# A change to a kernel

A Trainium2 kernel in raw Bass. Each change is traced through the code before it is run; then its result is given, and at the end why.

## The inputs

From the reference program:

~~~python
D_MODEL = 1024
BATCH = 1
SEQ = 512
DEPTH = 2
CTX_LEN = 256
GRID_W = 64
FOURIER_WIDTH = D_MODEL // 4
N_FOURIER_HEADS = 4
FOURIER_HEAD_DIM = FOURIER_WIDTH // N_FOURIER_HEADS
V_HEAD_DIM = 64
QK_NOPE_DIM = 64
QK_ROPE_DIM = 32
QK_HEAD_DIM = QK_NOPE_DIM + QK_ROPE_DIM
N_MLA_HEADS = (D_MODEL - FOURIER_WIDTH) // V_HEAD_DIM
MLA_WIDTH = N_MLA_HEADS * V_HEAD_DIM
Q_LORA_RANK = 384
KV_LORA_RANK = 128
MIX_WIDTH = FOURIER_WIDTH + MLA_WIDTH
IN_PROJ_WIDTH = FOURIER_WIDTH + Q_LORA_RANK + KV_LORA_RANK + QK_ROPE_DIM
D_FF = 2816
CONV_WIDTH = 3
ROPE_THETA = 10000.0
NORM_EPS = 1e-6
Q_BLOCK = 128
SOFTMAX_SCALE = QK_HEAD_DIM ** -0.5
N_MOD = 6
A_HEADS = 4
A_DK = 128
A_DV = 128
CONV_K = 4
B_HEADS = 4
B_DK = 128
B_DV = 128
CHUNK = 64
C_HEADS = 16
C_KV_HEADS = 4
C_GROUP = C_HEADS // C_KV_HEADS
C_HD = 64
WINDOW = 128
D_FF_2 = 4 * D_MODEL
PLE_DIM = 256
EPS = 1e-6
N_EVEN = (DEPTH + 1) // 2
N_ODD = DEPTH // 2
A_QK = A_HEADS * A_DK
A_V = A_HEADS * A_DV
def setup_inputs(seed=0):
    out = dict(first_inputs(seed))
    for name, value in second_inputs(seed + 1).items():
        if name != "x":
            out[name + "_2"] = value
    return out
def setup_inputs(seed=0):
    import zlib
    import numpy as np
    out = dict(_drawn_inputs(seed))
    spreads = {}
    factors = {'g_mix': 8.0,
     'b_fourier': 6.483,
     'g_q_a': 8.0,
     'g_kv_a': 8.0,
     'g_ffn': 4.046,
     'b_dw': 4.325,
     'i_bias_b_2': 200.0,
     'sinks_c_2': 2.7}
    for name, (base, spread) in spreads.items():
        noise = np.random.default_rng([zlib.crc32(name.encode()), seed]).standard_normal(out[name].shape)
        drawn = base * np.exp(spread * noise) if base else spread * noise
        out[name] = __import__('jax').numpy.asarray(drawn.astype(out[name].dtype))
    for name, factor in factors.items():
        out[name] = (out[name] * factor).astype(out[name].dtype)
    return out
~~~

## The kernel

This version passes the check below. Parts that the changes do not touch are left out, as marked.

~~~python
from contextlib import ExitStack, contextmanager
import numpy as np
import concourse.bass as bass
from concourse import mybir
from concourse.alu_op_type import AluOpType as ALU
ACT = mybir.ActivationFunctionType
F32 = mybir.dt.float32
I32 = mybir.dt.int32
AX = mybir.AxisListType.X
ds = bass.ds
P = 128
D = 1024
KT = D // P
NL, NC = 512, 256
W = NL + NC
EPS = 1e-6
# ... lines 17 to 37 left out
def vector_columns():
    at, n = {}, 0
    for name, cols in (
# ... lines 41 to 45 left out
        + [(f"gain{l}{i}", KT) for l in range(2) for i in range(4)]
# ... lines 47 to 54 left out
def shape_constants():
    parts = {}
    parts["ident"] = np.eye(P)
# ... lines 58 to 63 left out
    parts["cos1"] = np.tile(np.cos(ang), (8, 1))
    parts["sin1"] = np.tile(np.concatenate([-np.sin(ang), np.sin(ang)]), (4, 1))
# ... lines 66 to 68 left out
    parts["swap16"] = swap
# ... lines 70 to 75 left out
    parts["cb"] = cb
    for name, n in (("dft", NL), ("dftc", NC)):
        i = np.arange(n)
        w = 2 * np.pi * (np.outer(i, i) % n) / n
        for s, m in (("c", np.cos(w) / np.sqrt(n)), ("s", -np.sin(w) / np.sqrt(n))):
            parts[name + s] = m.reshape(n // P, P, n).transpose(1, 0, 2).reshape(P, -1)
    e, c = np.arange(P)[:, None], np.arange(P)[None, :]
    same = e // CHUNK == c // CHUNK
    parts["causal"] = (same & (e <= c)) * 1.0
    for lv in range(6):
        b = 1 << lv
        parts[f"lv{lv}"] = ((e // (2 * b) == c // (2 * b)) & (c % (2 * b) >= b) & (e % (2 * b) < b)) * 1.0
# ... lines 88 to 90 left out
    parts["sel"] = sel
    start = np.zeros((P, NL))
    start[:, ::CHUNK] = 1.0
    parts["keep"] = 1.0 - start
    parts["drop"] = start * -1e30
# ... lines 96 to 98 left out
    parts["swap32"] = sw
# ... lines 100 to 104 left out
    parts["window"] = m.reshape(WIN, -1)
    at, n = {}, 0
    for name, a in parts.items():
        at[name] = (n, a.shape[1])
        n += a.shape[1]
    return at, np.concatenate([np.asarray(a, np.float32) for a in parts.values()], 1)
# ... lines 111 to 135 left out
class Core:
    def __init__(self, nc, stack, total_units):
        self.nc = nc
        self.total = total_units
# ... lines 140 to 148 left out
        self.ONES = sb("ONES", P)
        self.ID = sb("ID", P)
        self.RS = sb("RS", W)
        self.MS = sb("MS", W)
        self.SQ = sb("SQ", 2 * W)
# ... lines 154 to 157 left out
        self.PS = stack.enter_context(nc.psum_tensor("PS", [P, 8 * 512], F32))
        sem = lambda name: stack.enter_context(nc.semaphore(name))
# ... lines 160 to 164 left out
        self.pool = [stack.enter_context(nc.semaphore(f"phase{i}")) for i in range(40)]
# ... lines 166 to 186 left out
    def bank(self, b, n=512, lo=0, p0=0, p1=P):
        return self.PS[p0:p1, 512 * b + lo:512 * b + lo + n]
    def x(self, k, lo=0, n=NL):
        return self.X[:, ds(k * W + lo, n)] if not isinstance(k, int) else self.X[:, k * W + lo:k * W + lo + n]
    def h(self, k, lo=0, n=NL):
# ... lines 192 to 195 left out
    def a(self, lo, n, p0=0, p1=P):
        if not isinstance(lo, int):
            return self.low[p0:p1, ds(lo, n)]
        if lo < self.border:
            assert lo + n <= self.border
            return self.low[p0:p1, lo:lo + n]
        return self.high[p0:p1, lo - self.border:lo - self.border + n]
@contextmanager
def phase(c, *names, **groups):
    wanted = [(name, None) for name in names] + list(groups.items())
    found, at = {}, 0
    for name, n in wanted:
        found[name] = c.pool[at] if n is None else c.pool[at:at + n]
        at += n or 1
    with c.nc.Block() as block:
        yield found, block
    c.nc.all_engine_barrier(sems_to_clear=range(c.pool[0].num, c.pool[-1].num + 1))
class Chain:
    def __init__(self, eng, sem):
        self.eng, self.sem, self.n = eng, sem, 0
    def __call__(self, ins):
        self.n += 1
        ins.then_inc(self.sem, 1)
        self.eng.wait_ge(self.sem, self.n)
# ... lines 220 to 236 left out
def start(c, args):
    with phase(c, "dma", "ones") as (s, block):
        @block.sync
        def _(sp):
# ... lines 241 to 243 left out
            sp.dma_start(c.ID[:], args["consts"][:, CAT["ident"][0]:CAT["ident"][0] + P]).then_inc(s["dma"], 16)
# ... lines 245 to 250 left out
        def _(act):
            for u in range(SLOTS):
                split_hi(c, act, u, u)
        @block.vector
        def _(dve):
            dve.memset(c.ONES[:], 1.0).then_inc(s["ones"], 1)
            dve.wait_ge(s["ones"], 1)
            for u in range(SLOTS):
                split_lo(c, dve, u, u)
def ada(c, args):
# ... lines 261 to 263 left out
    with phase(c, "silu", "summed", "row_out", "turned", "sums", "done", filled=ADA_SLOTS) as (s, block), \
# ... lines 265 to 267 left out
        def _(sp):
            for j in range(ADA_SLOTS):
                sp.dma_start(slot(j), args["w_ada"][j]).then_inc(s["filled"][j], 16)
            with sp.Fori(0, n // ADA_SLOTS - 1) as i:
                for j in range(ADA_SLOTS):
                    sp.wait_ge(s["done"], ADA_SLOTS * i + j + 1)
                    sp.dma_start(slot(j), args["w_ada"][ds(ADA_SLOTS * i + ADA_SLOTS + j, 1)]
                                 .rearrange("a p n -> p (a n)")).then_inc(s["filled"][j], 16)
        @block.scalar
        def _(act):
            act.activation(sc[:], c.vec("c", 0, 2 * KT), ACT.Silu).then_inc(s["silu"], 1)
            for g in range(DEPTH * groups):
                act.wait_ge(s["done"], KT * (g + 1))
                if g == groups:
                    act.wait_ge(s["turned"], 1)
                act.activation(rows[0:2, (g % groups) * UN:(g % groups + 1) * UN], c.PS[0:2, 1024 * (g % 2):1024 * (g % 2) + UN],
                               ACT.Copy).then_inc(s["row_out"], 1)
        @block.tensor
        def _(pe):
            pe.wait_ge(s["silu"], 1)
            for g in range(DEPTH * groups):
                if g >= 2:
                    pe.wait_ge(s["row_out"], g - 1)
                for k in range(KT):
# ... lines 292 to 295 left out
                    mm.then_inc(s["done"], 1)
                if g % groups == groups - 1:
                    pe.wait_ge(s["row_out"], g + 1)
                    l = g // groups
                    for m in range(tiles_l):
                        mm = pe.matmul(c.bank(4 + l, 2, 2 * m), rows[0:2, m * P:(m + 1) * P], c.ID[0:2, 0:2], start=True, stop=True)
                    mm.then_inc(s["turned"], 1)
        @block.vector
        def _(dve):
            for l in range(DEPTH):
                dve.wait_ge(s["turned"], l + 1)
                b = c.vec(f"b_ada{l}", 0, tiles_l).rearrange("p (m a) -> p m a", a=1).broadcast_to([P, tiles_l, 2])
                dve.tensor_tensor(c.MOD[:, l * 2 * tiles_l:(l + 1) * 2 * tiles_l].rearrange("p (m a) -> p m a", a=2),
                                  c.bank(4 + l, 2 * tiles_l).rearrange("p (m a) -> p m a", a=2),
                                  b, ALU.add).then_inc(s["sums"], 1)
def mod(c, l, part, k, cond):
    o = l * 2 * NMOD * KT
    j = o + 2 * (part * KT + k) + cond
# ... lines 314 to 320 stand in the diff
                if k >= 2:
# ... lines 322 to 328 stand in the diff
                    for q, lo, m in parts:
                        o = out(k, lo, m)
                        act.activation(o, o, ACT.Identity, bias=shift(k, q))
        @block.tensor
# ... lines 333 to 354 stand in the diff
def modulated_norm(c, l, g, part, n):
    conds = 2 if n > NL else 1
    def prep(dve, sem):
        i = 0
        for q in range(conds):
            o = l * 2 * NMOD * KT + 2 * (part + 1) * KT + q
            sc = c.MOD[:, o:o + 2 * KT - 1:2]
            a = c.AV[:, q * KT:(q + 1) * KT]
            dve.scalar_tensor_tensor(a, sc, 1.0, c.vec(g, 0, KT), ALU.add, ALU.mult).then_inc(sem, 1)
        dve.wait_ge(sem, conds)
    norm(c, c.x, c.h, KT, D, n, lambda k, q: c.AV[:, q * KT + k:q * KT + k + 1],
         lambda k, q: mod(c, l, part, k, q), prep)
def plain_norm(c, g, n=NL):
    norm(c, c.x, c.h, KT, D, n, lambda k, q: c.vec(g, k))
def linear(c, args, x, kt, n_tiles, n, scalar=None, vector=None, scalar2=None, vector2=None, extra=(), credit=None,
# ... lines 370 to 373 left out
    with phase(c, "x_hi", "x_lo", *extra, free=4, **groups) as (s, block):
        free = s["free"]
        def ahead(i, m, by):
            u = base + 4 * i + m + by
            if not isinstance(i, int):
                assert base + 4 * (turns - peel) + by <= c.total
            return u if not isinstance(i, int) or u < c.total else None
        @block.sync
        def _(sp):
            def turn(i):
                for m in range(4):
                    u = ahead(i, m, 4)
                    if u is not None:
                        sp.wait_ge(c.w_lo, base + 4 * i + m + 3)
                        src = args["stream"][u] if isinstance(u, int) else args["stream"][ds(u, 1)].rearrange("a p n -> p (a n)")
                        sp.dma_start(c.RING[:, (m % 2) * UN:(m % 2 + 1) * UN], src).then_inc(c.filled[m % 2], 16)
            loop(sp, turns, turn, peel)
# ... lines 391 to 410 left out
        def evacuator(eng, take, split, then):
            def turn(i):
                for m in range(4):
                    eng.wait_ge(c.units_done, base + 4 * i + m + 1)
                    if take is not None:
                        take(eng, i, m, c.PS[:, 1024 * m:1024 * m + n], s)
# ... lines 417 to 423 left out
        def _(act):
            if source is not None:
                for k in range(kt):
                    act.activation(xh[:, k * xw:k * xw + n], source(k, 0, n), ACT.Copy).then_inc(s["x_hi"], 1)
            evacuator(act, scalar, split_hi, scalar2)
        @block.vector
        def _(dve):
            if credit is not None:
                credit(dve, s)
            if source is not None:
                for k in range(kt):
                    dve.wait_ge(s["x_hi"], k + 1)
                    q = slice(k * xw, k * xw + n)
                    dve.tensor_tensor(xl[:, q], source(k, 0, n), xh[:, q].bitcast(F32), ALU.subtract).then_inc(s["x_lo"], 1)
            evacuator(dve, vector, split_lo, vector2)
    c.at += n_tiles
def residual(c, l, part, n):
    conds = [(0, 0, NL)] + ([(1, NL, NC)] if n > NL else [])
    def take(dve, i, m, acc, s):
        for q, lo, w in conds:
            x = c.x(4 * i + m, lo, w)
            ins = dve.scalar_tensor_tensor(x, acc[:, lo:lo + w], mod(c, l, part, 4 * i + m, q), x, ALU.mult, ALU.add)
        ins.then_inc(s["free"][m], 1)
    return take
def load(sp, sem, *pairs):
    for dst, src in pairs:
        sp.dma_start(dst, src).then_inc(sem, 16)
# ... lines 451 to 454 left out
def ffn_up(c, args, l, n, x, hidden, room, p0, tiles_p):
    parts = [(0, NL)] + ([(NL, NC)] if n > NL else [])
# ... lines 457 to 478 left out
    def vector(dve, i, m, acc, s):
        free = s["free"][m]
        dve.wait_ge(s["centre"], 4 * i + m + 1)
        for lo, w in parts:
            y = cv(m, lo + 1, w - 1)
            ins = dve.scalar_tensor_tensor(y, acc[:, lo:lo + w - 1], col("dw0_", i, m), y, ALU.mult, ALU.add)
        ins.then_inc(s["left"], 1)
        dve.wait_ge(s["left"], 4 * i + m + 1)
        for lo, w in parts:
            y = cv(m, lo, w - 1)
            ins = dve.scalar_tensor_tensor(y, acc[:, lo + 1:lo + w], col("dw2_", i, m), y, ALU.mult, ALU.add)
# ... lines 490 to 498 left out
            dve.tensor_tensor(place(hl, i, m), sg, place(hh, i, m).bitcast(F32), ALU.subtract).then_inc(s["lo"], 1)
    linear(c, args, x, KT, 2 * tiles_p, n, scalar, vector, scalar2, vector2, ("centre", "left", "gate", "product", "hi", "lo"),
           credit=lambda dve, s: dve.sem_inc(s["lo"], 2))
# ... lines 502 to 524 left out
def in_proj(c, args, l):
# ... lines 526 to 529 left out
    def scalar(act, i, m, acc, s):
        t = 4 * i + m
        n, rows = width(t), DROPE if t == 6 else P
        o = c.a(pr + t * W, n, 0, rows) if t < 7 else c.MS[:, 0:2]
        act.activation(o, c.PS[0:rows, 1024 * m:1024 * m + n], ACT.Copy).then_inc(s["free"][m], 1)
    with c.pair(W) as xp:
        linear(c, args, (c.h, xp), KT, 8, W, scalar, width=width)
def load_mixer(c, args, l):
    with phase(c, "dma") as (s, block):
        @block.sync
        def _(sp):
            load(sp, s["dma"],
                 (c.a(A1["WQ"], 3 * NHEAD * 96), args["wq"][l]), (c.a(A1["WKV"], 2 * NHEAD * 64), args["wkv"][l]),
                 (c.a(A1["WF"], 2 * FW), args["wf"][l]), (c.a(A1["COS"], NL), const(args, "cos1")),
                 (c.a(A1["SIN"], NL), const(args, "sin1")), (c.a(A1["SWAP"], P), const(args, "swap16")),
                 (c.a(A1["CB"], 2 * P), const(args, "cb")), (c.a(A1["DC"], 4 * NL), const(args, "dftc")),
                 (c.a(A1["DS"], 4 * NL), const(args, "dfts")), (c.a(A1["DCC"], 2 * NC), const(args, "dftcc")),
                 (c.a(A1["DSC"], 2 * NC), const(args, "dftcs")))
def fourier(c, args, l):
    pr, uv, ft = A1["PROJ"], A1["UV"], A1["FT"]
    parts = [(0, NL, "DC", "DS", 0)] + ([(NL, NC, "DCC", "DSC", 4)] if l == 0 else [])
    tt = 6 if l == 0 else 4
    with phase(c, "channels", "uv", "v", "v_out", "positions", "ft", "mixed", "h") as (s, block):
        @block.tensor
        def _(pe):
# ... lines 555 to 568 left out
            for q in range(2):
                for r, (lo, n, cs, sn, t0) in enumerate(parts):
# ... lines 571 to 577 left out
            for q in range(2):
                for r, (lo, n, *_) in enumerate(parts):
# ... lines 580 to 585 left out
        def _(act):
            for t in range(6):
                act.wait_ge(s["v"], t + 1)
                b = 6 if t % 2 == 0 else 0
                act.activation(c.a(A1["V"] + t * 768, 768), c.PS[:, 512 * b:512 * b + 768], ACT.Copy).then_inc(s["v_out"], 1)
            for q in range(2):
                act.wait_ge(s["mixed"], q + 1)
                b = (6, 0)[q]
                act.activation(c.h(q, 0, n), c.PS[:, 512 * b:512 * b + n], ACT.Identity,
                               bias=c.vec(f"b_four{l}", q)).then_inc(s["h"], 1)
        @block.vector
        def _(dve):
            for t in range(tt):
                dve.wait_ge(s["channels"], t + 1)
                dve.tensor_copy(c.a(uv + t * 4 * P, 4 * P), c.bank(t)).then_inc(s["uv"], 1)
            for q in range(2):
                dve.wait_ge(s["positions"], q + 1)
                dve.tensor_copy(c.a(ft + q * W, n), c.PS[:, 1024 * (q + 1):1024 * (q + 1) + n]).then_inc(s["ft"], 1)
def key_rope(c):
    pr, kt, t1 = A1["PROJ"] + 6 * W, A1["KTT"], A1["T1"]
    with phase(c, "swapped", "own", "rows") as (s, block):
        @block.tensor
        def _(pe):
            pe.matmul(c.bank(0, NL, p1=DROPE), c.a(A1["SWAP"], DROPE, 0, DROPE), c.a(pr, NL, 0, DROPE),
                      start=True, stop=True).then_inc(s["swapped"], 1)
        @block.vector
        def _(dve):
            link = Chain(dve, s["own"])
            dve.wait_ge(s["swapped"], 1)
            link(dve.tensor_tensor(c.a(t1, NL, 0, DROPE), c.bank(0, NL, p1=DROPE), c.a(A1["SIN"], NL, 0, DROPE), ALU.mult))
            link(dve.tensor_tensor(c.a(pr, NL, 0, DROPE), c.a(pr, NL, 0, DROPE), c.a(A1["COS"], NL, 0, DROPE), ALU.mult))
            link(dve.tensor_tensor(c.a(pr, NL, 0, DROPE), c.a(pr, NL, 0, DROPE), c.a(t1, NL, 0, DROPE), ALU.add))
            for h in range(4):
                dve.tensor_copy(c.a(kt + h * W, W, 64, 96), c.a(pr, W, 0, DROPE))
def heads_qk(c, l, g):
# ... lines 621 to 623 left out
    with phase(c, "q", "k", "r", "r_out", "swapped", "own", "out") as (s, block):
# ... lines 625 to 642 left out
        def _(act):
            act.wait_ge(s["r"], 1)
            act.activation(c.a(qr, nq), c.PS[:, 0:nq], ACT.Copy).then_inc(s["r_out"], 1)
            for j in range(2):
                act.wait_ge(s["k"], j + 1)
                b = (6, 2)[j]
                for p in range(2):
                    act.activation(c.a(kt + (2 * j + p) * W, W, 0, 64), c.PS[64 * p:64 * p + 64, 512 * b:512 * b + W], ACT.Copy)
        @block.vector
        def _(dve):
            link = Chain(dve, s["own"])
            for j in range(2):
                dve.wait_ge(s["q"], j + 1)
                for p in range(2):
                    b = 2 + 2 * j
                    ins = dve.tensor_copy(c.a(qt + (2 * j + p) * W, nq, 0, 64), c.PS[64 * p:64 * p + 64, 512 * b:512 * b + nq])
# ... lines 659 to 662 left out
            for h in range(4):
                r = slice(32 * h, 32 * h + 32)
                dve.tensor_tensor(c.a(qt + h * W, NL, 64, 96), c.a(qr, NL, 32 * h, 32 * h + 32),
                                  c.a(t1, NL, 32 * h, 32 * h + 32), ALU.add)
                if nq > NL:
                    dve.tensor_copy(c.a(qt + h * W + NL, NC, 64, 96), c.a(qr + NL, NC, 32 * h, 32 * h + 32))
def attention1(c, l, g):
# ... lines 670 to 691 left out
    with phase(c, "scores", "neg", "probs", "normed", "turned", "pt_a", "pt_v", "o", "o_out", "own") as (s, block):
        @block.tensor
        def _(pe):
# ... lines 695 to 703 left out
            def turn(a):
# ... lines 705 to 709 left out
                for k in range(n // P):
                    half = n // P // 2
                    out = c.bank(4 + (k >= half), P, (k % half) * P)
                    mm = pe.transpose(out, probs(a, k * P, P), c.ID[:])
# ... lines 714 to 738 left out
        def _(act):
            for a in range(len(steps) + 4):
                if a < len(steps):
# ... lines 742 to 745 left out
                    act.activation(probs(a, 0, n), c.PS[:, 1024 * (a % 2):1024 * (a % 2) + n], ACT.Exp,
                                   bias=c.a(NEG + a, 1), scale=SCALE1, accum_out=c.a(SUM + a, 1)).then_inc(s["probs"], 1)
                if 2 <= a < len(steps) + 2:
                    dst, src = turned_half(act, a - 2, 0)
                    act.activation(dst, src, ACT.Copy).then_inc(s["pt_a"], 1)
# ... lines 751 to 753 left out
        def _(dve):
            link = Chain(dve, s["own"])
            for a in range(len(steps) + 2):
                if a < len(steps):
                    h, i, k0, n = steps[a]
                    dve.wait_ge(s["scores"], a + 1)
                    link(dve.tensor_reduce(c.a(REC + 2 + a % 2, 1), c.PS[:, 1024 * (a % 2):1024 * (a % 2) + n], AX, ALU.max))
                    dve.tensor_scalar(c.a(NEG + a, 1), c.a(REC + 2 + a % 2, 1), -SCALE1, None, ALU.mult).then_inc(s["neg"], 1)
                if 1 <= a <= len(steps):
                    n = steps[a - 1][3]
                    dve.wait_ge(s["probs"], a)
                    link(dve.reciprocal(c.a(REC + a % 2, 1), c.a(SUM + a - 1, 1)))
                    dve.tensor_scalar(probs(a - 1, 0, n), probs(a - 1, 0, n), c.a(REC + a % 2, 1), None,
                                      ALU.mult).then_inc(s["normed"], 1)
                if a >= 2:
                    dst, src = turned_half(dve, a - 2, 1)
                    dve.tensor_copy(dst, src).then_inc(s["pt_v"], 1)
TW = NH2 * NL
A2 = {}
_at = 0
for _name, _n in (("OA", TW), ("OB", TW), ("ROWS", 9 * NL), ("COLS", 128), ("MASK", P), ("SMALL", 128),
                  ("SEL", NH2 * P), ("Q", TW), ("K", TW), ("V", TW), ("Z", TW), ("U", 0)):
# ... lines 776 to 782 stand in the diff
        A2[_name] = _at
        _at += _n
    assert _at <= 31000, _at
A2["END"] = _at
A2["T"], A2["LT"], A2["Y"], A2["FLOOR"] = A2["OB"], A2["OA"], A2["DEC"], A2["TT"]
A2["STATE"], A2["CV"] = A2["DEC"], A2["OA"]
BETA, GCUM, GREST, ACOL, KEXP, MROW, MTROW, IEXP, BCUM = range(9)
def row(c, r, n=NL, lo=0):
    return c.a(A2["ROWS"] + r * NL + lo, n, 0, NH2)
def by_chunk(ap):
    return ap.rearrange("p (n t) -> p n t", t=CHUNK)
def gate_rows(c, args):
    G, RT, R2 = A2["GATES"], A2["RT"], A2["RT2"]
    KEEP, DROP, SM = A2["KEEP"], A2["DROP"], A2["SMALL"]
    with phase(c, "dma", "gates", "act", "own") as (s, block):
        @block.sync
        def _(sp):
            load(sp, s["dma"], (c.a(G, KT * P), args["gates"]), (c.a(KEEP, NL), const(args, "keep")),
                 (c.a(DROP, NL), const(args, "drop")), (c.a(A2["SEL"], NH2 * P), const(args, "sel")),
                 (c.a(A2["MASK"], P), const(args, "causal")))
        @block.tensor
        def _(pe):
            pe.wait_ge(s["dma"], 80)
            for k in range(KT):
                mm = pe.matmul(c.bank(0), c.a(G + k * P, P), c.h(k), start=(k == 0), stop=(k == KT - 1))
            mm.then_inc(s["gates"], 1)
        rt = lambda r: c.a(RT + r * NL, NL, 0, NH2)
        r2 = lambda r: c.a(R2 + r * NL, NL, 0, NH2)
        both = lambda o: c.a(o, 2 * NL, 0, NH2)
        bias = lambda j: c.VEC[0:NH2, COL["rowb"] + j:COL["rowb"] + j + 1]
        @block.scalar
        def _(act):
# ... lines 815 to 817 left out
            act.wait_ge(s["own"], 6)
# ... lines 819 to 824 left out
        def _(dve):
            link = Chain(dve, s["own"])
# ... lines 827 to 831 left out
            link(dve.tensor_scalar(rt(0), rt(0), bias(1), None, ALU.add))
            link(dve.tensor_scalar(rt(1), rt(1), bias(3), -1.0, ALU.add, ALU.mult))
            link(dve.tensor_scalar(row(c, MROW), row(c, MROW), bias(2), None, ALU.add))
            dve.wait_ge(s["act"], 5)
            link(dve.scalar_tensor_tensor(both(RT), both(RT), 0.0, both(R2), ALU.max, ALU.add))
# ... lines 837 to 839 left out
            link(dve.tensor_tensor_scan(row(c, GCUM), keep, rt(0), 0.0, ALU.mult, ALU.add))
            link(dve.tensor_tensor_scan(row(c, BCUM), keep, rt(1), 0.0, ALU.mult, ALU.add))
# ... lines 842 to 845 left out
            link(dve.tensor_tensor_scan(row(c, KEXP), drop, row(c, ACOL), 0.0, ALU.add, ALU.max))
# ... lines 847 to 850 left out
            link(dve.tensor_tensor_scan(m(1, NCH), c.a(SM + 32, NCH, 0, NH2), c.a(SM + 48, NCH, 0, NH2), 0.0, ALU.max, ALU.add))
            before = wide(m(0, NCH).rearrange("p (n a) -> p n a", a=1))
            link(dve.tensor_tensor(by_chunk(row(c, MROW)), by_chunk(row(c, KEXP)), before, ALU.max))
            link(dve.tensor_tensor(row(c, MTROW), row(c, BCUM), row(c, MROW), ALU.add))
            link(dve.tensor_tensor(by_chunk(row(c, IEXP)), before, by_chunk(row(c, MROW)), ALU.subtract))
            link(dve.tensor_tensor(by_chunk(row(c, KEXP)), by_chunk(row(c, ACOL)), wide(last(MROW)), ALU.subtract))
def gate_columns(c):
    CO, TMP = A2["COLS"], A2["SMALL"]
    with phase(c, "turned", "copied", "exp", "own") as (s, block):
        @block.tensor
        def _(pe):
            for r in range(5):
                for t in range(4):
                    mm = pe.matmul(c.bank(0, NH2, (r * 4 + t) * NH2), row(c, r, P, t * P), c.ID[0:NH2, 0:NH2], start=True, stop=True)
            mm.then_inc(s["turned"], 1)
        @block.vector
        def _(dve):
            dve.wait_ge(s["turned"], 1)
            dve.tensor_copy(c.a(CO, 80), c.bank(0, 80)).then_inc(s["copied"], 1)
            dve.wait_ge(s["exp"], 3)
            dve.tensor_tensor(c.a(CO + 96, 16), c.a(CO + 80, 16), c.a(CO, 16), ALU.mult).then_inc(s["own"], 1)
            dve.wait_ge(s["own"], 1)
        @block.scalar
        def _(act):
            act.wait_ge(s["copied"], 1)
            act.activation(c.a(CO + 80, 16), c.a(CO + GCUM * 16, 16), ACT.Exp).then_inc(s["exp"], 1)
            act.activation(c.a(CO + GREST * 16, 16), c.a(CO + GREST * 16, 16), ACT.Exp).then_inc(s["exp"], 1)
            act.activation(c.a(CO + KEXP * 16, 16), c.a(CO + KEXP * 16, 16), ACT.Exp).then_inc(s["exp"], 1)
def token_col(c, r, t, h):
    o = A2["COLS"] + r * 16 + t * 4 + h
    return c.a(o, 1)
EXPG, BEXPG = 5, 6
def project_a(c, args):
    CV = A2["CV"]
# ... lines 885 to 887 left out
    def out(i, m):
        return c.a(A2["Q"] + (4 * i + m) * NL, NL)
# ... lines 890 to 895 left out
        act.wait_ge(s["free"][m], i + 2)
        act.activation(out(i, m), c.a(CV + m * NL, NL), ACT.Silu).then_inc(s["cv_free"], 1)
    def vector(dve, i, m, acc, s):
        if isinstance(i, int) and i == 3:
            return
        dve.wait_ge(s["tap3"], 4 * i + m + 1)
        for k in (2, 1, 0):
            d = 3 - k
            y = c.a(CV + m * NL + d, NL - d)
            ins = dve.scalar_tensor_tensor(y, acc[:, 0:NL - d], tap(k, i, m), y, ALU.mult, ALU.add)
            if k:
                ins.then_inc(s["taps"], 1)
                dve.wait_ge(s["taps"], 8 * i + 2 * m + 3 - k)
        ins.then_inc(s["free"][m], 1)
# ... lines 910 to 949 stand in the diff
    with phase(c, "dma", "bank_g", "bank_b", "bank_k", "bank_a", "bank_t", "act_done", "dec", "exp", "masked", "lt",
               "turn_k", "turn_v", "kb", "vb", "own", "att", "own_act", "rounds") as (s, block):
        @block.tensor
        def _(pe):
            for h in range(NH2):
                if h:
                    pe.wait_ge(s["rounds"], h)
                    pe.wait_ge(s["act_done"], h)
                pe.matmul(c.bank(0), sel(h), row(c, GCUM), start=True, stop=True).then_inc(s["bank_g"], 1)
                pe.matmul(c.bank(1), sel(h), row(c, BETA), start=True, stop=True).then_inc(s["bank_b"], 1)
                for b, x, sem in ((2, "K", s["bank_k"]), (3, "Q", s["bank_a"])):
                    for t in range(4):
                        mm = pe.matmul(c.bank(b, P, t * P), c.a(o["K"] + h * NL + t * P, P), c.a(o[x] + h * NL + t * P, P),
                                       start=True, stop=True)
                    mm.then_inc(sem, 1)
                for b, x, sem in ((4, "K", s["turn_k"]), (5, "V", s["turn_v"])):
                    for t in range(4):
                        mm = pe.transpose(c.bank(b, P, t * P), c.a(o[x] + h * NL + t * P, P), c.ID[:])
                    mm.then_inc(sem, 1)
        @block.vector
        def _(dve):
            link = Chain(dve, s["own"])
# ... lines 972 to 1016 left out
    id4 = c.ID[:].rearrange("p (a q) -> p a q", a=1).broadcast_to([P, 4, P])
    m4 = lambda ap: ap.rearrange("p (t q) -> p t q", q=P)
    LEVELS = 6
    coupling = lambda a, lo=0, n=NL: c.SQ[:, (a % 3) * NL + lo:(a % 3) * NL + lo + n]
    level_mask = lambda lv: c.MS[:, lv * P:lv * P + P]
    steps = [(lv, h) for lv in range(LEVELS) for h in range(NH2)]
    with phase(c, "dma", "bt", "y", "y_out", "z", "zt", "t_new", "tt_new") as (s, block):
        @block.sync
        def _(sp):
            load(sp, s["dma"], *((level_mask(lv), const(args, f"lv{lv}")) for lv in range(LEVELS)))
        @block.tensor
        def _(pe):
            def first(a):
# ... lines 1030 to 1035 left out
                for t in range(4):
                    rhs = c.ID[:] if lv == 0 else c.a(o["T"] + h * NL + t * P, P)
# ... lines 1038 to 1080 left out
        def _(act):
            for a in range(NH2, len(steps)):
                act.wait_ge(s["y"], a + 1)
                if a - NH2 >= 2:
                    act.wait_ge(s["zt"], a - NH2 - 1)
                act.activation(c.a(o["Y"] + (a % 2) * NL, NL), c.bank(a % 2), ACT.Copy).then_inc(s["y_out"], 1)
    with phase(c, "w", "u", "kb", "vb") as (s, block):
# ... lines 1088 to 1100 left out
        def _(act):
            for h in range(NH2):
                act.wait_ge(s["w"], h + 1)
                act.activation(c.a(o["KB"] + h * NL, NL), c.bank(h % 2), ACT.Copy).then_inc(s["kb"], 1)
        @block.vector
        def _(dve):
            for h in range(NH2):
                dve.wait_ge(s["u"], h + 1)
                dve.tensor_copy(c.a(o["VB"] + h * NL, NL), c.bank(2 + h % 2)).then_inc(s["vb"], 1)
def heads(c, name, lo, n, p0=0, p1=P):
    return c.a(A2[name], TW, p0, p1).rearrange("p (h t) -> p h t", t=NL)[:, :, lo:lo + n]
def delta_scan(c):
    o = A2
    VN = o["BT"]
    state = lambda n, h, m=1: c.a(o["STATE"] + (n % 2) * 4 * P + h * P, m * P)
    with phase(c, "zero", "ws", "vn", "out", "ds", "oa", "state") as (s, block):
# ... lines 1117 to 1140 left out
        def _(act):
            for n in range(NCH):
                act.wait_ge(s["out"], n + 1)
                act.activation(heads(c, "OA", n * CHUNK, CHUNK), c.bank(3 * (n % 2) + 1, 256).rearrange("p (h t) -> p h t", t=64),
                               ACT.Copy).then_inc(s["oa"], 1)
        @block.vector
        def _(dve):
            dve.memset(state(0, 0, 4), 0.0).then_inc(s["zero"], 1)
            dve.wait_ge(s["zero"], 1)
            for n in range(NCH):
# ... lines 1151 to 1160 left out
                for h in range(NH2):
                    dve.scalar_tensor_tensor(state(n + 1, h), state(n, h), c.a(o["SMALL"] + 64 + h * NCH + n, 1),
                                             c.bank(b + 2, P, h * P), ALU.mult, ALU.add).then_inc(s["state"], 1)
                dve.wait_ge(s["state"], 4 * n + 4)
def project_b(c, args):
    def scalar(act, i, m, acc, s):
        free = s["free"][m]
        dst = c.a(A2[("Q", "K", "Z", "V")[i]] + m * NL, NL)
# ... lines 1169 to 1173 left out
        linear(c, args, (c.h, xp), KT, 16, NL, scalar, peel=4)
    values_by_token(c, lambda h: A2["V"] + h * NL, NH2, lambda t: A2["V"] + t * NL)
def values_by_token(c, src, n, dst):
    with phase(c, "turned", "out") as (s, block):
        @block.tensor
        def _(pe):
            for t in range(4):
                for h in range(n):
                    mm = pe.transpose(c.bank(t, P, h * P), c.a(src(h) + t * P, P), c.ID[:])
            mm.then_inc(s["turned"], 1)
        @block.vector
        def _(dve):
            dve.wait_ge(s["turned"], 1)
            for t in range(4):
                dve.tensor_copy(c.a(dst(t), n * P), c.bank(t, n * P)).then_inc(s["out"], 1)
def mlstm_inner(c):
    o = A2
    sel = lambda h: c.a(o["SEL"] + h * P, P, 0, NH2)
    with phase(c, "bank_m", "bank_i", "bank_t", "bank_a", "turn_k", "dec", "exp", "own", "rounds", "act_done") as (s, block):
        @block.tensor
        def _(pe):
            for h in range(NH2):
# ... lines 1196 to 1204 left out
                for t in range(4):
                    mm = pe.transpose(c.bank(4, P, t * P), c.a(o["K"] + h * NL + t * P, P), c.ID[:])
                mm.then_inc(s["turn_k"], 1)
        @block.vector
        def _(dve):
            link = Chain(dve, s["own"])
# ... lines 1211 to 1244 left out
def mlstm_scan(c):
    o = A2
    state = lambda n, z, h, m=1: c.a((o["STATE"], o["BT"])[n % 2] + (z * 4 + h) * P, m * P)
    with phase(c, "zero", "out", "ds", "ob", "state") as (s, block):
        @block.tensor
        def _(pe):
            def update(n):
# ... lines 1252 to 1254 left out
                for h in range(NH2):
                    kw = c.a(o["KD"] + h * NL + t * P, P, r, r + 64)
                    pe.matmul(c.bank(b + 1, P, h * P), kw, c.a(o["V"] + t * NL + h * P, P, r, r + 64), start=True, stop=True)
                    mm = pe.matmul(c.bank(b + 2, P, h * P), kw, c.ONES[r:r + 64, :], start=True, stop=True)
# ... lines 1259 to 1261 left out
            for n in range(NCH):
# ... lines 1263 to 1270 left out
                for h in range(NH2):
                    att = c.a(o["ATT"] + h * NL + lo, 64, r, r + 64)
                    for z in range(2):
                        out = c.bank(b, 64, z * 256 + h * 64)
                        pe.matmul(out, state(n, z, h), c.a(o["Q"] + h * NL + lo, 64), start=True, stop=False)
                        inner = c.a(o["V"] + t * NL + h * P, P, r, r + 64) if z == 0 else c.ONES[r:r + 64, :]
# ... lines 1277 to 1279 left out
        def _(act):
            for n in range(NCH):
                act.wait_ge(s["out"], n + 1)
                for z, name in ((0, "OB"), (1, "KB")):
                    ins = act.activation(heads(c, name, n * CHUNK, CHUNK),
                                         c.bank(3 * (n % 2), 256, z * 256).rearrange("p (h t) -> p h t", t=64), ACT.Copy)
                ins.then_inc(s["ob"], 1)
        @block.vector
        def _(dve):
            dve.memset(state(0, 0, 0, 8), 0.0).then_inc(s["zero"], 1)
            dve.wait_ge(s["zero"], 1)
            for n in range(NCH - 1):
# ... lines 1292 to 1295 left out
                for z in range(2):
                    for h in range(NH2):
                        dve.scalar_tensor_tensor(state(n + 1, z, h), state(n, z, h), c.a(o["SMALL"] + 64 + h * NCH + n, 1),
                                                 c.bank(b + 1 + z, P, h * P), ALU.mult, ALU.add).then_inc(s["state"], 1)
                dve.wait_ge(s["state"], 8 * n + 8)
    with phase(c, "own") as (s, block):
        @block.vector
        def _(dve):
            link = Chain(dve, s["own"])
            den, num, floor = c.a(o["KB"], TW), c.a(o["OB"], TW), c.a(o["FLOOR"], TW)
            link(dve.scalar_tensor_tensor(den, den, -1.0, den, ALU.mult, ALU.max))
            link(dve.tensor_tensor(den, den, floor, ALU.max))
            link(dve.reciprocal(den, den))
            link(dve.tensor_tensor(num, num, den, ALU.mult))
def after(c, args, x, gain, dst=None, bias=None):
# ... lines 1311 to 1318 left out
    add_norm(c, gain, dst)
def add_norm(c, gain, dst):
    def add(dve, scaled, own):
        dve.wait_ge(scaled, KT)
        for k in range(KT):
            dve.tensor_tensor(c.x(k), c.x(k), dst(k, 0, NL), ALU.add)
    norm(c, dst, dst, KT, D, NL, lambda k, q: c.vec(gain, k), post=add)
def ffn2(c, args, l):
    plain_norm(c, f"gain{l}2")
    with c.pair(NL) as xp, c.pair(NL) as hidden, c.room(4 * NL) as room, c.room(KT * NL) as total:
        hh, hl, hw = hidden
        re = lambda m: room[:, m * NL:m * NL + NL]
        y = lambda k, lo, n: total[:, k * NL + lo:k * NL + lo + n]
# ... lines 1332 to 1345 left out
            dve.tensor_tensor(place(hl, i, m), re(m), place(hh, i, m).bitcast(F32), ALU.subtract).then_inc(s["lo"][m], 1)
        def credit(dve, s):
            for m in range(4):
                dve.sem_inc(s["lo"][m], 1)
        x = (c.h, xp)
        for p, m in ffn_parts(32):
            linear(c, args, x, KT, m, NL, scalar, vector, scalar2, vector2, ("relu", "hi"), credit, groups={"lo": 4})
            x = xp
            def take(dve, i, m, acc, s):
# ... lines 1355 to 1357 left out
                else:
                    dve.tensor_tensor(t, t, acc, ALU.add).then_inc(s["free"][m], 1)
            linear(c, args, hidden, KT, KT, NL, vector=take)
        add_norm(c, f"gain{l}3", y)
# ... lines 1362 to 1364 left out
def gated_embedding_in(c, args, l):
    WP, PL, SG = 0, 2 * D, 2 * D + 2 * NL
    with phase(c, "dma", "sums", "copied") as (s, block):
        @block.sync
        def _(sp):
            load(sp, s["dma"], (c.a(WP, 2 * D), args["wple"][l]), (c.a(PL, 2 * NL), args["ple"][l]))
        @block.tensor
        def _(pe):
            pe.wait_ge(s["dma"], 32)
            for m in range(KT):
                for k in range(2):
                    mm = pe.matmul(c.bank(m), c.a(WP + k * D + m * P, P), c.a(PL + k * NL, NL), start=(k == 0), stop=(k == 1))
                mm.then_inc(s["sums"], 1)
        @block.vector
        def _(dve):
            for m in range(KT):
                dve.wait_ge(s["sums"], m + 1)
                dve.tensor_copy(c.h(m), c.bank(m)).then_inc(s["copied"], 1)
# ... lines 1383 to 1385 left out
    def vector(dve, i, m, acc, s):
# ... lines 1387 to 1390 left out
        dve.tensor_tensor(h, h, c.x(4 * i + m), ALU.add).then_inc(s["free"][m], 1)
    with c.pair(NL) as xp:
        linear(c, args, (c.x, xp), KT, KT, NL, scalar, vector, extra=("sig", "prod"))
# ... lines 1394 to 1401 left out
def positions(c, args):
# ... lines 1403 to 1409 left out
    with phase(c, "dma", "own", "sin") as (s, block):
        @block.sync
        def _(sp):
            load(sp, s["dma"], (c.a(o["SWAP"], P), const(args, "swap32")), (c.a(o["MASK"], 1024), const(args, "window")),
                 (c.a(T, NL).bitcast(I32), args["positions"]))
        @block.vector
        def _(dve):
            link = Chain(dve, s["own"])
# ... lines 1418 to 1421 left out
            link(dve.tensor_scalar(k, ang, 1.0 / two_pi, magic, ALU.mult, ALU.add))
            link(dve.tensor_scalar(k, k, magic, None, ALU.subtract))
            for part in (c1, c2, c3):
                link(dve.scalar_tensor_tensor(ang, k, -part, ang, ALU.mult, ALU.add))
            link(dve.tensor_scalar(ang, ang, 3.141592, -3.141592, ALU.min, ALU.max))
            link(dve.scalar_tensor_tensor(t, ang, -1.0, ang, ALU.mult, ALU.min))
            link(dve.tensor_scalar(t, t, float(np.pi / 2), None, ALU.add))
# ... lines 1429 to 1434 left out
        def _(act):
            act.wait_ge(s["own"], 10)
            act.activation(c.a(o["SIN"], NL), c.a(T + NL, NL), ACT.Sin).then_inc(s["sin"], 1)
            act.activation(c.a(o["COS"], NL), c.a(T + 3 * NL, NL), ACT.Sin).then_inc(s["sin"], 1)
# ... lines 1439 to 1443 left out
        linear(c, args, (c.h, xp), KT, 12, NL, scalar, peel=3)
# ... lines 1445 to 1447 left out
def finish_c(c):
    o, place = A3, place_c
    values_by_token(c, lambda h: o["VT"] + h * NL, 2, lambda t: o["V"] + (t + 1) * 256)
    with phase(c, "swapped", "sined", "own", "done") as (s, block):
        @block.tensor
        def _(pe):
            for j in range(10):
                if j >= 8:
                    pe.wait_ge(s["sined"], j - 7)
                pe.matmul(c.bank(j % 8), c.a(o["SWAP"], P), c.a(place(j), NL), start=True, stop=True).then_inc(s["swapped"], 1)
        @block.vector
        def _(dve):
            for j in range(10):
                x, t = c.a(place(j), NL), c.a(o["T"] + (j % 4) * NL, NL)
                dve.wait_ge(s["swapped"], j + 1)
                dve.tensor_tensor(t, c.bank(j % 8), c.a(o["SIN"], NL), ALU.mult).then_inc(s["sined"], 1)
                dve.tensor_tensor(x, x, c.a(o["COS"], NL), ALU.mult).then_inc(s["own"], 1)
                dve.wait_ge(s["sined"], j + 1)
                dve.wait_ge(s["own"], j + 1)
                dve.tensor_tensor(x, x, t, ALU.add).then_inc(s["done"], 1)
def attention2(c):
# ... lines 1469 to 1471 left out
    S, PT, ST = o["S"], o["PT"], o["ST"]
# ... lines 1473 to 1475 left out
    with phase(c, "scores", "masked", "neg", "sink", "probs", "normed", "turned", "pt_a", "pt_v", "o", "o_out", "own") as (s, block):
        @block.tensor
        def _(pe):
            def score(a):
# ... lines 1480 to 1482 left out
                for j in range(4):
                    mm = pe.matmul(c.PS[:, (a % 2) * 1024 + j * 256:(a % 2) * 1024 + j * 256 + 256],
# ... lines 1485 to 1487 left out
            def turn(a):
# ... lines 1489 to 1492 left out
                for j in range(8):
                    mm = pe.transpose(c.PS[:, 2048 + j * P:2048 + j * P + P], c.a(S + (a % 2) * NK + j * P, P), c.ID[:])
# ... lines 1495 to 1536 left out
        def _(dve):
            link = Chain(dve, s["own"])
            for a in range(NQH + 1):
                if a < NQH:
# ... lines 1541 to 1544 left out
                    dve.scalar_tensor_tensor(x, c.PS[:, (a % 2) * 1024:(a % 2) * 1024 + NK], scale, c.a(o["MASK"], NK),
                                             ALU.mult, ALU.add).then_inc(s["masked"], 1)
                    dve.wait_ge(s["masked"], a + 1)
                    m = c.a(col(MAX, a), 4)
                    link(dve.tensor_reduce(m, x.rearrange("p (j k) -> p j k", j=4), AX, ALU.max))
# ... lines 1550 to 1555 left out
                if a < NQH:
# ... lines 1557 to 1559 left out
                    link(dve.tensor_tensor(den, den, c.a(col(SINK, a), 4), ALU.add))
                    link(dve.reciprocal(rec, den))
# ... lines 1562 to 1565 left out
def block2(c, args):
    o = A2
# ... lines 1568 to 1571 left out
    with c.low_room(border):
# ... lines 1573 to 1576 left out
        with c.high_room(o["END"] - border):
            unit_norms(c, [tile("Q", h) for h in heads_of] + [tile("K", h) for h in heads_of],
                       [(float(P), float(P) * EPS)] * NH2 + [(1.0, EPS)] * NH2)
            delta_inner(c, args)
            delta_scan(c)
            unit_norms(c, [tile("OA", h) for h in heads_of], [(1.0 / P, EPS)] * NH2, gain=lambda h: c.vec("norm_a"),
                       times=[tile("Z", h) for h in heads_of])
        project_b(c, args)
        with c.high_room(o["END"] - border):
            mlstm_inner(c)
            mlstm_scan(c)
            unit_norms(c, [tile("OB", h) for h in heads_of], [(1.0 / P, EPS)] * NH2, gain=lambda h: c.vec("norm_b", h),
                       times=[tile("Z", h) for h in heads_of])
# ... lines 1590 to 1629 left out
def store(c, args, name):
    with phase(c, "out") as (s, block):
        @block.sync
        def _(sp):
            sp.dma_start(args[name].rearrange("p (k n) -> p k n", k=KT),
                         c.X[:].rearrange("p (k n) -> p k n", k=KT)[:, :, 0:NL]).then_inc(s["out"], 16)
            sp.wait_ge(s["out"], 16)
# ... lines 1637 to 1644 left out
def lay_out(x, c, ctx, c_ctx, w_ada, b_ada, g_mix, w_in, w_fourier, b_fourier, g_q_a, w_q_b, g_kv_a, w_kv_b, w_out,
# ... lines 1646 to 1665 left out
    for l in range(2):
        for i in range(4):
            put(f"gain{l}{i}", np.asarray(norm_gains_2)[l, i])
# ... lines 1669 to 1731 left out
~~~

## The check

Each version is built for the chip and then run in the instruction-level simulator with its race detector on. The run must end, and the outputs must be finite and agree with the reference within bounds. A version can fail by a data race, a semaphore race, a deadlock, NaN or inf, wrong values, a read of memory that it has not written, or a refusal by the build. The simulator fills memory that was never written with NaN and refuses most reads of bytes that still belong to an earlier tile.

## Change 1, to the kernel above

~~~diff
--- before.py
+++ after.py
@@ -314,7 +314,9 @@
     return c.MOD[:, j:j + 1] if isinstance(k, int) else c.MOD[:, ds(j, 1)]
 def norm(c, src, out, nk, size, n, gain, shift=None, scale_prep=None, post=None):
     parts = [(0, 0, min(n, NL))] + ([(1, NL, n - NL)] if n > NL else [])
-    with phase(c, "squared", "summed", "mean", "root", "scaled", "own", "prep") as (s, block):
+    nt = n // P
+    ROOT = c.RS[:, 0:nt]
+    with phase(c, "squared", "summed", "mean", "root", "diagonal", "spread", "scaled", "own", "prep") as (s, block):
         @block.scalar
         def _(act):
             for k in range(nk):
@@ -322,7 +324,7 @@
                     act.wait_ge(s["summed"], k - 1)
                 act.activation(c.SQ[:, (k % 2) * W:(k % 2) * W + n], src(k, 0, n), ACT.Square).then_inc(s["squared"], 1)
             act.wait_ge(s["mean"], 1)
-            act.activation(c.RS[:, 0:n], c.MS[:, 0:n], ACT.Sqrt).then_inc(s["root"], 1)
+            act.activation(ROOT, ROOT, ACT.Sqrt).then_inc(s["root"], 1)
             if shift is not None:
                 for k in range(nk):
                     act.wait_ge(s["scaled"], (k + 1) * len(parts))
@@ -333,22 +335,30 @@
         def _(pe):
             for k in range(nk):
                 pe.wait_ge(s["squared"], k + 1)
-                for q, lo, m in parts:
-                    mm = pe.matmul(c.PS[:, lo:lo + m], c.ONES[:], c.SQ[:, (k % 2) * W + lo:(k % 2) * W + lo + m],
-                                   start=(k == 0), stop=(k == nk - 1))
+                for t in range(nt):
+                    mm = pe.matmul(c.bank(7, 1, k * nt + t), c.SQ[:, (k % 2) * W + t * P:(k % 2) * W + t * P + P], c.ONES[:, 0:1],
+                                   start=True, stop=True)
                 mm.then_inc(s["summed"], 1)
-        @block.vector
-        def _(dve):
+            for t in range(nt):
+                pe.wait_ge(s["diagonal"], t + 1)
+                mm = pe.matmul(c.PS[:, t * P:t * P + P], c.ONES[:], c.MS[:, t * P:t * P + P], start=True, stop=True)
+            mm.then_inc(s["spread"], 1)
+        @block.vector
+        def _(dve):
+            link = Chain(dve, s["own"])
             if scale_prep is not None:
                 scale_prep(dve, s["prep"])
             dve.wait_ge(s["summed"], nk)
-            dve.tensor_scalar(c.MS[:, 0:n], c.PS[:, 0:n], 1.0 / size, EPS, ALU.mult, ALU.add).then_inc(s["mean"], 1)
+            link(dve.tensor_reduce(ROOT, c.bank(7, nk * nt).rearrange("p (k t) -> p t k", t=nt), AX, ALU.add))
+            dve.tensor_scalar(ROOT, ROOT, 1.0 / size, EPS, ALU.mult, ALU.add).then_inc(s["mean"], 1)
             dve.wait_ge(s["root"], 1)
-            dve.reciprocal(c.RS[:, 0:n], c.RS[:, 0:n]).then_inc(s["own"], 1)
-            dve.wait_ge(s["own"], 1)
+            link(dve.reciprocal(ROOT, ROOT))
+            for t in range(nt):
+                dve.tensor_scalar(c.MS[:, t * P:t * P + P], c.ID[:], c.RS[:, t:t + 1], None, ALU.mult).then_inc(s["diagonal"], 1)
+            dve.wait_ge(s["spread"], 1)
             for k in range(nk):
                 for q, lo, m in parts:
-                    dve.scalar_tensor_tensor(out(k, lo, m), src(k, lo, m), gain(k, q), c.RS[:, lo:lo + m],
+                    dve.scalar_tensor_tensor(out(k, lo, m), src(k, lo, m), gain(k, q), c.PS[:, lo:lo + m],
                                              ALU.mult, ALU.mult).then_inc(s["scaled"], 1)
             if post is not None:
                 post(dve, s["scaled"], s["own"])
@@ -776,7 +786,6 @@
     A2[_name] = _at
     _at += _n
 for _parts in ((("GATES", KT * P), ("RT", 2 * NL), ("RT2", 2 * NL), ("KEEP", NL), ("DROP", NL)),
-               (("MEANS", 8 * NL),),
                (("DEC", NL), ("TMP", NL), ("TT", TW), ("ATT", TW), ("KB", TW), ("KD", TW), ("VB", TW), ("BT", 2 * NL))):
     _at = A2["U"]
     for _name, _n in _parts:
@@ -910,40 +919,62 @@
     with c.pair(NL) as xp:
         linear(c, args, (c.h, xp), KT, 16, NL, scalar, vector, extra=("tap3", "taps", "cv_free"),
                credit=lambda dve, s: dve.sem_inc(s["cv_free"], 4), peel=1)
-def unit_norms(c, tiles_of, scales, eps=EPS, gain=None, times=None):
-    n = len(tiles_of)
-    with phase(c, "squared", "summed", "mean", "root", "own", "done") as (s, block):
-        MEAN = A2["MEANS"]
+def unit_norms(c, tiles_of, scales, gain=None, times=None):
+    n, nt = len(tiles_of), NL // P
+    ROOT = lambda j=0, m=n: c.RS[:, j * nt:(j + m) * nt]
+    def diagonal(j, t):
+        a = (j % 3) * NL + t * P
+        return c.SQ[:, a:a + P]
+    with phase(c, "squared", "summed", "mean", "root", "diagonal", "spread", "own", "done", "gained") as (s, block):
         @block.scalar
         def _(act):
             for j in range(n):
                 if j >= 2:
                     act.wait_ge(s["summed"], j - 1)
                 act.activation(c.SQ[:, (j % 2) * W:(j % 2) * W + NL], tiles_of[j], ACT.Square).then_inc(s["squared"], 1)
-            for j in range(n):
-                act.wait_ge(s["mean"], j + 1)
-                act.activation(c.a(MEAN + j * NL, NL), c.a(MEAN + j * NL, NL), ACT.Sqrt).then_inc(s["root"], 1)
+            act.wait_ge(s["mean"], n)
+            act.activation(ROOT(), ROOT(), ACT.Sqrt).then_inc(s["root"], 1)
         @block.tensor
         def _(pe):
             for j in range(n):
                 pe.wait_ge(s["squared"], j + 1)
-                pe.matmul(c.bank(j), c.ONES[:], c.SQ[:, (j % 2) * W:(j % 2) * W + NL], start=True, stop=True).then_inc(s["summed"], 1)
+                for t in range(nt):
+                    mm = pe.matmul(c.bank(7, 1, j * nt + t), c.SQ[:, (j % 2) * W + t * P:(j % 2) * W + t * P + P], c.ONES[:, 0:1],
+                                   start=True, stop=True)
+                mm.then_inc(s["summed"], 1)
+            for j in range(n):
+                pe.wait_ge(s["diagonal"], nt * (j + 1))
+                if j >= 7:
+                    pe.wait_ge(s["gained"], j - 6)
+                for t in range(nt):
+                    mm = pe.matmul(c.bank(j % 7, P, t * P), c.ONES[:], diagonal(j, t), start=True, stop=True)
+                mm.then_inc(s["spread"], 1)
         @block.vector
         def _(dve):
             for j in range(n):
                 dve.wait_ge(s["summed"], j + 1)
                 mul, add = scales[j]
-                dve.tensor_scalar(c.a(MEAN + j * NL, NL), c.bank(j), mul, add, ALU.mult, ALU.add).then_inc(s["mean"], 1)
-            link = Chain(dve, s["own"])
+                dve.tensor_scalar(ROOT(j, 1), c.bank(7, nt, j * nt), mul, add, ALU.mult, ALU.add).then_inc(s["mean"], 1)
+            dve.wait_ge(s["root"], 1)
+            dve.reciprocal(ROOT(), ROOT()).then_inc(s["own"], 1)
+            dve.wait_ge(s["own"], 1)
+            def diagonals(j):
+                if j >= 3:
+                    dve.wait_ge(s["spread"], j - 2)
+                for t in range(nt):
+                    dve.tensor_scalar(diagonal(j, t), c.ID[:], c.RS[:, j * nt + t:j * nt + t + 1], None, ALU.mult).then_inc(s["diagonal"], 1)
+            diagonals(0)
             for j in range(n):
-                dve.wait_ge(s["root"], j + 1)
-                r = c.a(MEAN + j * NL, NL)
-                link(dve.reciprocal(r, r))
+                if j + 1 < n:
+                    diagonals(j + 1)
+                dve.wait_ge(s["spread"], j + 1)
+                x, r = tiles_of[j], c.bank(j % 7)
                 if gain is None:
-                    dve.tensor_tensor(tiles_of[j], tiles_of[j], r, ALU.mult).then_inc(s["done"], 1)
+                    dve.tensor_tensor(x, x, r, ALU.mult).then_inc(s["gained"], 1)
                 else:
-                    link(dve.scalar_tensor_tensor(tiles_of[j], tiles_of[j], gain(j), r, ALU.mult, ALU.mult))
-                    dve.tensor_tensor(tiles_of[j], tiles_of[j], times[j], ALU.mult).then_inc(s["done"], 1)
+                    dve.scalar_tensor_tensor(x, x, gain(j), r, ALU.mult, ALU.mult).then_inc(s["gained"], 1)
+                    dve.wait_ge(s["gained"], j + 1)
+                    dve.tensor_tensor(x, x, times[j], ALU.mult).then_inc(s["done"], 1)
 def delta_inner(c, args):
     o = A2
     sel = lambda h: c.a(o["SEL"] + h * P, P, 0, NH2)
~~~

### Trace

1. The diff, hunk by hunk.
 - `norm` header: adds `nt = n // P`, `ROOT = c.RS[:, 0:nt]`, and the semaphores `diagonal` and `spread`.
 - `norm` scalar: Sqrt now runs on `ROOT` (nt columns) instead of n columns.
 - `norm` tensor: sums go one column at a time into bank 7, and a second product writes `c.PS[:, t*P...]` from `c.MS`.
 - `norm` vector: reduces bank 7 into `ROOT`, then scale, reciprocal, diagonals into `c.MS`; the final multiply reads `c.PS`.
 - `A2` table: the `MEANS` group goes.
 - `unit_norms`: `eps` is dropped. Sums go to bank 7 columns `j*nt+t`, roots to `c.RS`, diagonals to `c.SQ` in three slots, spreads to banks `j % 7`. New semaphores are `diagonal`, `spread` and `gained`.

2. Arithmetic of the column sum. `matmul(out, lhsT, rhs)` gives lhsT.T @ rhs. With lhsT = SQ[128, 128] and rhs = ONES[128, 1], out[m, 0] is the sum over partitions p of SQ[p, tP+m], so token m of tile t sits on partition m. ONES.T @ diag(r) then puts r[m] in column m of every partition. That is the row-broadcast factor the old code had, so the values are right.

3. Sizes in `norm`. For n = 768, nk = 8: nt = 6, and columns k*6+t run 0..47 of bank 7. For n = 512: nt = 4, columns 0..31. The view `"p (k t) -> p t k"` has nt groups of nk, and the reduce over k gives [P, nt], which matches `ROOT`. The diagonals use MS columns 0..767, and MS is W = 768 wide. The spread writes PS 0..767; tile t = 4 starts at 512, so no product crosses a bank.

4. Can `start=True` on each one-column product destroy earlier columns? The Trainium skill's PSUM page says the flag clears written bits over the bank, not data. Nothing accumulates across these products, so the stored sums stay.

5. Ordering in `norm`. At k = 0 and 1, PE waits `squared` 1 and 2. At k = 2, ACT waits `summed` 1 before reusing SQ slot 0. At k = 7, `summed` reaches 8. DVE does `wait_ge(s["summed"], nk)` before it touches bank 7, and PE writes bank 7 no more after that. `link(tensor_reduce)` completes before the scaling; `mean` 1 releases ACT, `root` 1 releases DVE, and `link(reciprocal)` completes before the diagonals read RS. PE waits `diagonal` 1..nt and writes banks 0 and 1 while DVE writes only SBUF. DVE waits `spread` 1 and then reads banks 0 and 1. No bank there has two engines at once.

6. Does a changed `own` count hurt `post`? `own` stands at 2 when `post` runs, where it stood at 1. The printed `add` in `add_norm` waits only `scaled` at KT and does not use `own`. Any other `post` is in lines left out, so nothing is concluded from them.

7. Operands. The diagonal's scalar is a [P, 1] column of RS, in and out in SBUF. The final `scalar_tensor_tensor` has one tensor from PSUM, one from SBUF. In `unit_norms`, `x` and the bank likewise form one PSUM input. These are legal for VectorE.

8. `MEANS` removal. It took 8*512 = 4096 columns from `U`; the last group alone contains five TW of 2048 and more, so it is the larger one, and `END` is set after that last group and does not depend on `MEANS`. The printed `unit_norms` calls pass no `eps`.

9. `unit_norms`, SBUF side. n = 8 for Q and K, 4 otherwise; `ROOT` uses up to 32 columns of RS. SQ is 1536 wide, and slots 0, 512, 1024 each take 512. DVE starts the diagonals only after all `summed`, so no Square tile is still being read. Diagonal j = 3 waits `spread` 1, j = 7 waits `spread` 5: slot j%3 is released each time.

10. `unit_norms`, spreads. PE at j = 0 waits `diagonal` 4 and writes bank 0; at j = 3 it waits 16 and writes bank 3; at j = 7 it waits `gained` 1 and rewrites bank 0. DVE multiplies tile j from bank j % 7 while PE may fill bank (j+1) % 7, a different one. With j = 6 in bank 6, bank 7 is never a spread target. The product with `times` waits `gained` j+1, so the read-after-write on DVE is covered.

11. `unit_norms`, the sums. Can PE write bank 7 while DVE reads it? PE's loop is `pe.wait_ge(s["squared"], j + 1)`, four products into `c.bank(7, 1, j * nt + t)`, then `summed`. DVE's loop is `dve.wait_ge(s["summed"], j + 1)` and `tensor_scalar(ROOT(j, 1), c.bank(7, nt, j * nt), ...)`.
 - j = 0: PE writes columns 0..3 and sets `summed` = 1. DVE starts reading columns 0..3. PE needs only `squared` >= 2 for columns 4..7. ACT needs no wait for j = 0 and 1, so `squared` = 2 can already be there.
 - j = 3: DVE reads 12..15 after `summed` 4; PE proceeds to 16..19 on `squared` 5.
 - j = 6: DVE reads 24..27, PE writes 28..31. At j = 7 PE has no further sum.

12. Does any line hold PE back? `mean` is waited only by ACT, at n, after all squares are done. ACT's Square waits `summed`, which PE raises. Nothing PE waits on in this loop follows a DVE read. The old code put each j in its own `c.bank(j)`; the new one puts all eight in one bank, and the wait needed then was not added. The bytes are disjoint, but both accesses cover all 128 partitions of bank 7. The PSUM page counts a TensorE write and a VectorE read of one bank and quadrant at one time as a collision even at disjoint columns, with wrong data for the reader.

13. Deadlock check: PE's second loop waits `diagonal`, which needs `root`, which needs `mean` n, which needs `summed` n, raised before it. `gained` 1 at j = 7 needs only `spread` 1. No cycle.

14. Weighing. `norm` closes because of `wait_ge(s["summed"], nk)`. The fault is in the sum loop of `unit_norms`: PE's writes to bank 7 for j+1 are unordered with DVE's read of bank 7 for j, from the first call with Q and K. The ordering is missing on every schedule; whether the accesses overlap depends on timing. A detector that compared bytes only would let it through, which is the remaining doubt. The forecast is a race reported as a PSUM bank conflict.

Verdict before the run: it fails with a data race (chance of passing: 27 in 100).

### Result

The version failed with a data race.

~~~text
PsumBankConflict: PSUM bank conflict (core 0): DVE READ(PS) and the earlier PE WRITE(PS) both use PSUM bank 7, partitions 0-31, and nothing orders them: the earlier instruction is PE instruction #8187 and engine DVE is only synchronized with PE instructions through #8183.
Prior Instruction I-14895 :  PE Matmult out=[dt.float32@PS_set+3591:[[4096, 128], [1, 1]]] in=[dt.float32@ONES_set:[[128, 128], [1, 1]], dt.float32@SQ_set+1152:[[1536, 128], [1, 128]]] start_tensor_calc=True stop_tensor_calc=True tile_size=(128, 128) tile_position=(0, 0)  update:S[phase1]++1
Current Instruction I-14970 : DVE TensorScalarPtr wait:S[phase1]>=1 out=[dt.float32@RS_set:[[768, 128], [1, 4]]] in=[dt.float32@PS_set+3584:[[4096, 128], [1, 4]], 128, 0.000128] op0=AluOpType.mult reverse0=False op1=AluOpType.add reverse1=False apply_transpose=False is_tensor_scalar_addr=False is_scalar_tensor_tensor=False is_tensor_tensor_scan=False negate_second_output=False  update:S[phase2]++1
~~~

## Trying a fix

Steps 11 and 12 found it. PE's write to `PS_set+3591` is j = 1, t = 3, incrementing `S[phase1]`, the semaphore `summed`. DVE's read of four columns at `PS_set+3584` is j = 0 and waits only `S[phase1]>=1`. DVE must wait for all n sums.

~~~diff
--- before.py
+++ after.py
@@ -952,6 +952,6 @@
         @block.vector
         def _(dve):
+            dve.wait_ge(s["summed"], n)
             for j in range(n):
-                dve.wait_ge(s["summed"], j + 1)
                 mul, add = scales[j]
                 dve.tensor_scalar(ROOT(j, 1), c.bank(7, nt, j * nt), mul, add, ALU.mult, ALU.add).then_inc(s["mean"], 1)
~~~

With `summed` at n, every write to bank 7 in the phase has completed before DVE's first read, and later spreads use only `j % 7`. PE and ACT raise `summed` and `squared` without waiting on DVE, so no cycle appears. The diagonals in `c.SQ` also stay behind the last sum. What remains is a second fault in the unreached spread loop or later calls, or values out of bounds; none shows in the printed lines, so passing is likely. Chance of passing: 90 in 100.

The patched version passed the check.

The run confirms that the order over bank 7 now holds; the patched version was not run on a chip. The patch cures the fault and keeps the packed sums. It gives up the overlap of DVE's scaling with later squares and sums. "DVE must wait for all n sums" is too strong: PE could instead wait for `mean` to reach j before the sums of tile j.

## Why change 1 failed

The deciding rule is that two engines may not use one PSUM bank and quadrant at the same time, even in disjoint columns. It is in the Trainium skill's PSUM page. Before change 1 each tile was summed into its own `c.bank(j)`, so these lines were safe. The fault could also show on a chip: the page reports a hardware error and wrong data for the reader. Whether the accesses overlap there was not run.

The trace in hindsight. The forecast was right. Steps 11 and 12 decided it, and both hold. Step 14's doubt about a detector that "compared bytes only" is settled: the checker goes by bank and partitions. Step 6 left other `post` functions open because their lines are left out; the patched version passed with the changed count of `own`, which gives no sign of a fault there. The trace named no second fault, and the run showed none.

To carry over. When per-tile PSUM results that had a bank each are packed into columns of one bank on the same quadrants, check that every read there is ordered against every write: the reader waits for the last write, or it waits for the write of its own tile and the writer waits for that read before it writes the next. Disjoint columns do not separate two engines; different quadrants or different banks do.
